# A change to a kernel

A Trainium2 kernel in Tile. Each change is traced through the code before it is run; then its result is given, and at the end why.

## The inputs

From the reference program:

~~~python
D_MODEL = 1024
BATCH = 1
SEQ = 1024
DEPTH = 1
HYENA_WIDTH = D_MODEL // 2
ATTN_WIDTH = D_MODEL - HYENA_WIDTH
ATTN_HEAD_DIM = 64
ATTN_HEADS = ATTN_WIDTH // (2 * ATTN_HEAD_DIM)
IN_WIDTH = 3 * HYENA_WIDTH + 3 * ATTN_WIDTH
FILTER_EMB_DIM = 33
FILTER_ORDER = 64
FILTER_TARGET = 1e-2
FILTER_FAST_DECAY_PCT = 0.3
FILTER_SLOW_DECAY_PCT = 1.5
D_FF = 4 * D_MODEL
ROPE_THETA = 10000.0
Q_BLOCK = 128
NORM_EPS = 1e-6
SUBLN_EPS = 1e-5
kernel_name = 'hybrid_hyena_diffattn_encoder_block'
F32 = jnp.float32
_first_inputs = setup_inputs
_narrow_inputs = setup_inputs
~~~

The reference program's inputs, by name, type and shape:

~~~text
x: float32 [1, 1024, 1024]
attn_pre_gain: float32 [1, 1024]
attn_post_gain: float32 [1, 1024]
w_in: float32 [1, 1024, 3072]
conv_w: float32 [1, 3, 1536]
conv_b: float32 [1, 1536]
filt_w1: float32 [1, 33, 64]
filt_b1: float32 [1, 64]
filt_w2: float32 [1, 64, 64]
filt_b2: float32 [1, 64]
filt_w3: float32 [1, 64, 64]
filt_b3: float32 [1, 64]
filt_w4: float32 [1, 64, 1024]
filt_freq: float32 [1, 64]
filt_bias: float32 [1, 512]
lam_q1: float32 [1, 64]
lam_k1: float32 [1, 64]
lam_q2: float32 [1, 64]
lam_k2: float32 [1, 64]
subln_gain: float32 [1, 128]
w_out: float32 [1, 1024, 1024]
mlp_pre_gain: float32 [1, 1024]
mlp_post_gain: float32 [1, 1024]
w_up: float32 [1, 1024, 4096]
w_down: float32 [1, 4096, 1024]
~~~

## The kernel

This version passes the check below. Parts that the changes do not touch are left out, as marked.

~~~python
import math
import concourse.bass as bass
import concourse.tile as tile
from concourse import mybir
from concourse.masks import make_identity
from concourse._compat import with_exitstack
F32 = mybir.dt.float32
F32R = mybir.dt.float32r
I32 = mybir.dt.int32
AF = mybir.ActivationFunctionType
ALU = mybir.AluOpType
AX = mybir.AxisListType
PSUM = bass.MemoryType.PSUM
P = 128
D = 1024
L = 1024
KT = D // P
# ... lines 18 to 57 left out
def encoder_block(ctx, tc, a, out):
# ... lines 59 to 61 left out
    V = nc.vector
    G = nc.gpsimd
    cp = ctx.enter_context(tc.tile_pool(name="cp", bufs=1))
    sm = ctx.enter_context(tc.tile_pool(name="sm", bufs=4))
    S = ctx.enter_context(tc.tile_pool(name="S", bufs=1))
    ps = ctx.enter_context(tc.tile_pool(name="ps", bufs=1, space=PSUM))
    turn = [0]
    NBUF = {"A": 32, "B": 12, "W": 6, "T": 8, "U": 6}
    def slot(tag, shape, dt, name):
        return S.tile(shape, dt, tag=tag, bufs=NBUF[tag], name=name)
    def bank(name, tag=None):
# ... lines 73 to 75 left out
        return ps.tile([P, 512], F32, tag=tag, bufs=2 if tag == "t" else 1, name=name)
    def bank2(name):
        return ps.tile([P, 1024], F32, tag="b2", bufs=2, name=name)
    def f32(t):
        return t.bitcast(F32)
    def rsqrt(v, n, name):
        r = sm.tile([P, n], F32, tag=f"rs_r{n}", bufs=2, name=name + "_r")
        h = sm.tile([P, n], F32, tag=f"rs_h{n}", bufs=2, name=name + "_h")
        t = sm.tile([P, n], F32, tag=f"rs_t{n}", bufs=2, name=name + "_t")
        V.tensor_scalar(out=r.bitcast(I32), in0=v.bitcast(I32), scalar1=-0.5, scalar2=1597463007.0,
                        op0=ALU.mult, op1=ALU.add)
        V.tensor_scalar(out=h, in0=v, scalar1=-0.5, scalar2=None, op0=ALU.mult)
# ... lines 88 to 96 left out
    def mean_rstd(ssq, n, name):
        v = sm.tile([P, n], F32, tag="rs_v", name=name + "_v")
        r = sm.tile([P, n], F32, tag="rs_r", name=name + "_r")
        t = sm.tile([P, n], F32, tag="rs_t", name=name + "_t")
        act(out=t, in_=ssq, func=AF.Sqrt, scale=1.0 / D, bias=eps_t)
        V.tensor_scalar(out=v, in0=ssq, scalar1=-0.5 / D, scalar2=-0.5 * EPS, op0=ALU.mult, op1=ALU.add)
        V.reciprocal(out=r, in_=t)
        if n == 1:
            V.scalar_tensor_tensor(out=t, in0=r, scalar=v, in1=r, op0=ALU.mult, op1=ALU.mult)
        else:
            V.tensor_tensor(out=t, in0=r, in1=r, op=ALU.mult)
            V.tensor_tensor(out=t, in0=t, in1=v, op=ALU.mult)
        V.scalar_tensor_tensor(out=r, in0=t, scalar=1.5, in1=r, op0=ALU.add, op1=ALU.mult)
        return r
# ... lines 111 to 114 left out
            (G if eng == "P" else V).tensor_copy(out=out, in_=in_)
    def less(eng, out, in_, hi):
        (G if eng == "P" else V).tensor_tensor(out=out, in0=in_, in1=f32(hi), op=ALU.subtract)
# ... lines 118 to 126 left out
    ov = out[0].rearrange("(p j) d -> j p d", j=8)
    xs = []
    def load_x(i):
        xt = slot("T", [P, D], F32, f"x{i}")
        nc.sync.dma_start(out=xt, in_=xv[i])
        xs.append(xt)
# ... lines 133 to 138 left out
    def load_rows():
# ... lines 140 to 142 left out
        for n, nm in enumerate(("filt_b1", "filt_b2", "filt_b3", "filt_freq")):
# ... lines 144 to 152 left out
        V.tensor_copy(out=to, in_=colp[:, 0:n])
# ... lines 154 to 159 left out
    def col_raw(w, c, name, tag="W"):
# ... lines 161 to 163 left out
    def col_split(raw, name, tag="W"):
# ... lines 165 to 171 left out
    def col_weights(w, c, name, tag="W"):
# ... lines 173 to 175 left out
    def pair_raw(t, pr):
        c0 = 1536 + 512 * t + 256 * pr
        raws = []
        for kh in range(2):
            raw = slot("W", [P, 4, 256], F32, f"wq{t}{pr}{kh}_raw")
            nc.sync.dma_start(out=raw, in_=a["w_in"][0].rearrange("(k p) n -> p k n", p=P)[:, 4 * kh:4 * kh + 4, c0:c0 + 256])
            raws.append(raw.rearrange("p k (g z j) -> p z (k g) j", z=2, j=32))
        return raws
    def pair_split(raws, t, pr, z):
        hi = slot("W", [P, KT, P], F32R, f"wq{t}{pr}{z}_hi")
        lo = slot("W", [P, KT, P], F32R, f"wq{t}{pr}{z}_lo")
# ... lines 187 to 191 left out
    def project_k(c, hf, k):
# ... lines 193 to 197 left out
        for n, (w, s) in enumerate(((hi, 0), (hi, 1), (lo, 0))):
# ... lines 199 to 209 left out
    def square(i):
        xn[i] = slot("U" if i < 4 else "B", [P, D], F32, f"xn{i}")
        act(out=xn[i], in_=xs[i], func=AF.Square, accum_out=ssq[:, i:i + 1])
    def normalize(i0, n):
        r = mean_rstd(ssq[:, i0:i0 + n], n, f"n1_{i0}")
        for i in range(n):
            V.tensor_scalar(out=xn[i0 + i], in0=xs[i0 + i], scalar1=r[:, i:i + 1], scalar2=None, op0=ALU.mult)
    def norm1_t(hf, k):
        tp = bank(f"n1t{hf}_{k}")
        for i in range(4):
            nc.tensor.transpose(out=tp[:, i * P:(i + 1) * P], in_=xn[4 * hf + i][:, k * P:(k + 1) * P], identity=ident)
        hi = slot("A", [P, 512], F32R, f"hT{k}_{hf}_0")
        lo = slot("A", [P, 512], F32R, f"hT{k}_{hf}_1")
        act(out=hi, in_=tp, func=AF.Identity, scale=pre_gain(k))
        V.scalar_tensor_tensor(out=lo, in0=tp, scalar=pre_gain(k), in1=f32(hi), op0=ALU.mult, op1=ALU.subtract)
# ... lines 225 to 281 left out
    def load_fwd():
        for j in range(4):
            t = slot("B", [P, 2, 2, 2, P], F32R, f"fw{j}")
            G.dma_start(out=t.rearrange("p a b c k -> p (a b c k)"), in_=a["c_fwd"][j])
            fwd.append(t)
    SLOT = [((0, 2, 1, 3)[j % 4], j // 4) for j in range(8)]
    def dft(pt, col, j, cs, rhs):
        for n, (s, o) in enumerate(((0, 0), (0, 1), (1, 0))):
            mm(out=pt[:, col:col + 256], lhsT=fwd[j // 2][:, j % 2, cs, s, :], rhs=rhs(j, o), start=(n == 0), stop=(n == 2))
    RE, IM = slice(0, 256), slice(256, 512)
    ADD, SUB, MUL = ALU.add, ALU.subtract, ALU.mult
    def tt(eng, out, x, y, op):
        (G if eng == "P" else V).tensor_tensor(out=out, in0=x, in1=y, op=op)
# ... lines 295 to 307 left out
    def eight(direct, crossed, nm, E):
# ... lines 309 to 354 left out
        V.scalar_tensor_tensor(out=oo[:, 0, RE], in0=cr1[0], scalar=-1.0, in1=a1[:, RE], op0=MUL, op1=SUB)
# ... lines 356 to 359 left out
        for n, sg in enumerate((-HALF, HALF)):
            V.scalar_tensor_tensor(out=ny[:, n, :], in0=oo[:, n, :], scalar=sg, in1=ey[:, n, :], op0=MUL, op1=ADD)
        for n, sg in enumerate((HALF, -HALF)):
            V.scalar_tensor_tensor(out=ey[:, n, :], in0=oo[:, n, :], scalar=sg, in1=ey[:, n, :], op0=MUL, op1=ADD)
        yield ny, ey
    def filter_mlp():
# ... lines 366 to 392 left out
        V.tensor_tensor(out=wsd[:, 0, :], in0=w4[:, 0, :], in1=w4[:, 1, :], op=ALU.add)
        V.tensor_tensor(out=wsd[:, 1, :], in0=w4[:, 0, :], in1=w4[:, 1, :], op=ALU.subtract)
# ... lines 395 to 397 left out
        hs = [sm.tile([P, 512], F32R, tag="gr", bufs=2, name=f"h3{g}") for g in range(2)]
        hl = slot("B", [P, 512], F32R, "h3l")
        for g in range(2):
            own, other = slice(64 * g, 64 * g + 64), slice(64 - 64 * g, 128 - 64 * g)
# ... lines 402 to 405 left out
    def filter_spectrum(hf):
        dec = []
        for i in range(2):
            t = slot("T", [P, 4, 256], F32, f"dec{hf}_{i}")
            nc.sync.dma_start(out=t, in_=a["c_decay"][4 * i:4 * i + 4, :, hf * 256:hf * 256 + 256].rearrange("t p c -> p t c"))
            dec.append(t)
# ... lines 412 to 414 left out
        for i in range(8):
            g, n0 = i // 4, (i % 4) * P
            pt = bank(f"hsp{hf}_{i}")
            own = slice(64 * g, 64 * g + 64)
# ... lines 419 to 429 left out
        nm = f"g{hf}"
# ... lines 431 to 443 left out
    def conv_unit(hf, uv):
        c0, nm = hf * 256, f"u{hf}"
        bk, cp_ = {}, {}
        def fetch(j, copy=None):
# ... lines 448 to 450 left out
            if copy:
                cp_[j] = sm.tile([P, 512], F32, tag="gr", bufs=2, name=f"{copy}{j}{nm}")
# ... lines 453 to 460 left out
        def filters(kt):
            out = []
            for m in range(2):
                g = slot("T", [P, 2, 2, 256], F32, f"G{m}{nm}{kt}")
                nc.sync.dma_start(out=g.rearrange("p s c n -> p s (c n)"), in_=g_dram[hf][2 * kt + m])
                out.append(g)
# ... lines 467 to 511 left out
        V.scalar_tensor_tensor(out=oo[:, 0, RE], in0=cr1[0], scalar=-1.0, in1=a1[:, RE], op0=MUL, op1=SUB)
# ... lines 513 to 520 left out
        for o_, sgs in ((ny, (-HALF, HALF)), (ey, (HALF, -HALF))):
            for n, sg in enumerate(sgs):
                V.scalar_tensor_tensor(out=o_[:, n, :], in0=oo[:, n, :], scalar=sg, in1=ey[:, n, :], op0=MUL, op1=ADD)
# ... lines 524 to 527 left out
        nm = f"u{hf}{kt}"
# ... lines 529 to 545 left out
        V.tensor_tensor(out=ab[:, 0, :], in0=y0, in1=y1, op=ALU.add)
        yield T512
        V.tensor_tensor(out=ab[:, 1, :], in0=y2, in1=y3, op=ALU.add)
        yield T512
        V.tensor_tensor(out=df[:, 0, :], in0=y0, in1=y1, op=ALU.subtract)
        yield T512
        V.tensor_tensor(out=df[:, 1, 0:256], in0=y3[:, 256:512], in1=y2[:, 256:512], op=ALU.subtract)
        yield T256
        V.tensor_tensor(out=df[:, 1, 256:512], in0=y2[:, 0:256], in1=y3[:, 0:256], op=ALU.subtract)
# ... lines 555 to 564 left out
    for step in ORDER:
# ... lines 566 to 571 left out
        else:
            convs[step] = short_conv(step, "U", f"sc{step}")
            if step >= 8:
                x1c = convs[step - 4]
                V.tensor_tensor(out=x1c, in0=x1c, in1=convs[step], op=ALU.mult)
                uvT.append(x1c)
    uv = [[slot("B", [P, 2, HW], F32R, f"uv{j}_{s}") for s in range(2)] for j in range(4)]
    def turn_uv():
        order = (4, 0, 6, 2, 5, 1, 7, 3)
        tps = {}
        def turn(j):
            tp = tps[j] = bank(f"uvt{j}")
            for c in range(4):
                nc.tensor.transpose(out=tp[:, c * P:(c + 1) * P], in_=uvT[c][:, j * P:(j + 1) * P], identity=ident)
            act(out=uv[SLOT[j][0]][0][:, SLOT[j][1], :], in_=tp, func=AF.Copy)
        turn(order[0])
        for n, j in enumerate(order):
# ... lines 589 to 597 left out
    def turned_by(t, out, pt, table):
        if t == 0:
            V.scalar_tensor_tensor(out=out, in0=pt, scalar=DH ** -0.5, in1=table, op0=MUL, op1=MUL)
        else:
            V.tensor_tensor(out=out, in0=pt, in1=table, op=MUL)
# ... lines 603 to 606 left out
    def step_pe(us):
        clock["PE"] += us
        while beside and clock["DVE"] < clock["PE"]:
            try:
                clock["DVE"] += next(beside[0])
            except StopIteration:
                beside.pop(0)
# ... lines 614 to 622 left out
    def rotary_a(t, pr, pa):
        nm = f"{t}{pr}"
        ac, as_ = (slot("U", [P, L], F32, f"a{x}{nm}") for x in "cs")
# ... lines 626 to 629 left out
    def rotary_b(t, pr, pb, ac, as_):
        nm = f"{t}{pr}"
        bs, bc = (slot("U", [P, L], F32, f"b{x}{nm}") for x in "sc")
# ... lines 633 to 635 left out
        for z, (x_, y_, op) in enumerate(((ac, bs, SUB), (bc, as_, ADD))):
# ... lines 637 to 640 left out
            for s_, half in enumerate((hi, lo)):
                (nc.scalar, nc.gpsimd)[s_].dma_start(
                    out=qk_dram[t][2 * pr:2 * pr + 2, :, s_, 32 * z:32 * z + 32, :].rearrange("h c j l -> (h c) j l"), in_=f32(half))
    with tc.manual_schedule(engines=MAN):
# ... lines 645 to 659 left out
        for n, (t, pr) in enumerate(todo):
# ... lines 661 to 668 left out
        for c in range(4):
            stream(c, {4: [lambda: x0_next(c + 1)]} if c < 3 else {})
            o = short_conv(c, "U", f"x0_{c}")
            vector(3.0)
            nc.sync.dma_start(out=x0_dram[c], in_=o)
        while beside:
            step_pe(1.0)
    vv = {}
    def v_weights(pr):
        ws = []
        for kh in range(2):
# ... lines 680 to 682 left out
            ws.append(col_split_as(raw, nm, "B", [P, 4, 256], ELV[pr]))
# ... lines 684 to 702 left out
    wv.append(v_weights(1))
# ... lines 704 to 725 left out
    def inverse_split(j, hf):
# ... lines 727 to 738 left out
        else:
            sm_, df_ = (IM, RE) if j == 1 else (RE, IM)
            sd = sm.tile([P, 512], F32, tag="gr", bufs=2, name=f"sd{j}{hf}")
# ... lines 742 to 744 left out
            if j == 1:
                V.scalar_tensor_tensor(out=q, in0=sd, scalar=HALF, in1=ra, op0=MUL, op1=ADD)
                yield
                V.scalar_tensor_tensor(out=ra, in0=sd, scalar=-HALF, in1=ra, op0=MUL, op1=ADD)
            else:
                for z, sg in ((RE, -HALF), (IM, HALF)):
                    V.scalar_tensor_tensor(out=q[:, z], in0=sd[:, z], scalar=sg, in1=ra[:, z], op0=MUL, op1=ADD)
                    V.scalar_tensor_tensor(out=ra[:, z], in0=sd[:, z], scalar=-sg, in1=ra[:, z], op0=MUL, op1=ADD)
# ... lines 753 to 774 left out
    for n, nm in enumerate(("lam_q1", "lam_k1", "lam_q2", "lam_k2")):
# ... lines 776 to 779 left out
        V.tensor_tensor(out=lprod[:, n, :], in0=lamv[:, 2 * n, :], in1=lamv[:, 2 * n + 1, :], op=ALU.mult)
    V.tensor_reduce(out=lsum, in_=lprod, axis=AX.X, op=ALU.add)
# ... lines 782 to 784 left out
    V.tensor_tensor(out=nlam, in0=lexp[:, 1:2], in1=lexp[:, 0:1], op=ALU.subtract)
    V.tensor_scalar(out=nlam, in0=nlam, scalar1=LAM_INIT, scalar2=None, op0=ALU.subtract)
    stacks = {}
    def load_stacks(hd):
        even = hd % 2 == 0
        for c in range(2):
            q = slot("W" if even else "T", [P, L], F32R, f"stQ{hd}{c}")
            k = slot("W" if even else "B", [P, L], F32R, f"stK{hd}{c}")
# ... lines 793 to 795 left out
            k = slot("W" if even else "T", [P, L], F32R, f"stk{hd}{c}")
# ... lines 797 to 799 left out
    def score(n):
        hd, qt = divmod(n, 8)
        nm = f"{hd}_{qt}"
        if qt == 0:
            soft[hd, "r0"] = sm.tile([P, 8], F32, tag="r0s", name=f"r0s{hd}")
        soft["m", n] = sm.tile([P, 2], F32, tag="nmax", name="nm" + nm)
        soft["r", n] = sm.tile([P, 2], F32, tag="r1", name="r1" + nm)
        soft["s", n] = [bank2(f"s{e}_{nm}") for e in range(2)]
        qs = slice(qt * P, qt * P + P)
        halves = [slice(kh * 512, kh * 512 + 512) for kh in range(2)]
        for e in range(2):
            for z, part in enumerate("Kk"):
# ... lines 812 to 814 left out
    def exponential(n, e):
        hd, qt = divmod(n, 8)
        nmax = soft["m", n]
        V.tensor_reduce(out=nmax[:, e:e + 1], in_=soft["s", n][e], axis=AX.X, op=ALU.max, negate=True)
        pc = slot("U", [P, L], F32, f"p{e}_{n}")
        act(out=pc, in_=soft["s", n][e], func=AF.Exp, bias=nmax[:, e:e + 1],
            accum_out=soft[hd, "r0"][:, qt:qt + 1] if e == 0 else soft["r", n][:, 0:1])
# ... lines 822 to 824 left out
        V.reciprocal(out=r1[:, 1:2], in_=r1[:, 0:1])
# ... lines 826 to 828 left out
        V.scalar_tensor_tensor(out=r1[:, 1:2], in0=r1[:, 1:2], scalar=nlam, in1=soft[hd, "r0"][:, qt:qt + 1],
                               op0=ALU.mult, op1=ALU.mult)
    def mix(n):
        pp, r1 = [soft["p", n, e] for e in range(2)], soft["r", n]
        V.scalar_tensor_tensor(out=pp[0], in0=pp[1], scalar=r1[:, 1:2], in1=pp[0], op0=ALU.mult, op1=ALU.add)
# ... lines 834 to 842 left out
    def values(n):
        h, i = divmod(n, 4)
        hd = h // 2
        if i == 0:
            soft["ov", h] = bank(f"o{h}", "o")
            if h % 2 == 0:
                soft["ss", hd] = sm.tile([P, 8], F32, tag="oss", name=f"oss{hd}")
        wt = soft["wt", n]
        for k in range(KT):
            mm(out=soft["ov", h][:, i * P:(i + 1) * P], lhsT=wt[:, k // 4, (k % 4) * P:(k % 4) * P + P],
               rhs=vv[hd // 2, k // 4][:, k % 4, (hd % 2) * P:(hd % 2) * P + P], start=(k == 0), stop=(k == 7))
    def values_out(n):
# ... lines 855 to 857 left out
        osb, op = soft["o", h], soft["ov", h]
        act(out=osb[:, 1, i * P:(i + 1) * P], in_=op[:, i * P:(i + 1) * P], func=AF.Square,
            accum_out=soft["ss", h // 2][:, 4 * (h % 2) + i:4 * (h % 2) + i + 1])
        if i == 3:
            act(out=osb[:, 0, :], in_=op, func=AF.Copy)
    def norm_scale(hd, hfs):
        n, c0 = 4 * len(hfs), 4 * hfs[0]
        v = sm.tile([P, n], F32, tag=f"rs_v{n}", bufs=2, name=f"vsl{hd}{c0}")
        r0s = soft[hd, "r0"][:, c0:c0 + n]
        V.scalar_tensor_tensor(out=v, in0=r0s, scalar=SUB_EPS, in1=r0s, op0=ALU.mult, op1=ALU.mult)
        yield
        V.scalar_tensor_tensor(out=v, in0=soft["ss", hd][:, c0:c0 + n], scalar=1.0 / P, in1=v, op0=ALU.mult, op1=ALU.add)
        yield
        r = yield from rsqrt(v, n, f"sl{hd}{c0}")
        for z, hf in enumerate(hfs):
# ... lines 873 to 879 left out
    def norm_t(h):
        tp = soft["ot", h] = bank(f"ot{h}", "x")
        for i in range(4):
            nc.tensor.transpose(out=tp[:, i * P:(i + 1) * P], in_=soft["o", h][:, 1, i * P:(i + 1) * P], identity=ident)
    def norm_hi(h):
# ... lines 885 to 887 left out
        act(out=ycat[4 + hd][hf][0], in_=soft["ot", h], func=AF.Copy, scale=sub8)
    def norm_lo(h):
        yd = ycat[4 + h // 2][h % 2]
        V.scalar_tensor_tensor(out=yd[1], in0=soft["ot", h], scalar=sub8, in1=f32(yd[0]), op0=MUL, op1=SUB)
    wo = {}
    def out_weights(k, eng):
        tag = "WWWBBUUU"[k]
        wo[k] = [slot(tag, [P, D], F32R, f"wo{k}{s}") for s in range(2)]
        hi, lo = wo[k]
        for h_ in range(2):
            sl = slice(h_ * 512, h_ * 512 + 512)
            raw = sm.tile([P, 512], F32, tag="gr", bufs=2, name=f"wo_raw{k}{h_}")
            nc.sync.dma_start(out=raw, in_=a["w_out"][0, k * P:(k + 1) * P, sl])
            rounded(eng[0], hi[:, sl], raw)
            less(eng[1], lo[:, sl], raw, hi[:, sl])
# ... lines 903 to 906 left out
    def out_product(i, cs):
# ... lines 908 to 910 left out
        for c in cs:
            for n, (s, o) in enumerate(((0, 0), (0, 1), (1, 0))):
                for mh in range(2):
                    sl = slice(mh * 512, mh * 512 + 512)
                    mm(out=mixed[i][:, sl], lhsT=ycat[c][hf][s][:, q0:q0 + P], rhs=wo[c][o][:, sl],
# ... lines 916 to 918 left out
    def at(n, fn, *args):
        plan.setdefault(n, []).append((fn, args))
# ... lines 921 to 933 left out
    def finish(fn, *args):
        for _ in slow.pop((fn, args), ()):
# ... lines 936 to 940 left out
    def second_half(j, hf):
        for _ in halves.pop((j, hf)):
# ... lines 943 to 950 left out
    for i, n in enumerate(VSTEP):
# ... lines 952 to 973 left out
    for k, n in enumerate(WSTEP):
# ... lines 975 to 1014 left out
    gb1 = cp.tile([P, D], F32, tag="gb1", name="gb1")
    nc.sync.dma_start(out=gb1, in_=a["attn_post_gain"].broadcast_to([P, D]))
    gb2 = cp.tile([P, D], F32, tag="gb2", name="gb2")
    nc.sync.dma_start(out=gb2, in_=a["mlp_pre_gain"].broadcast_to([P, D]))
    SINGLE = ("tt", "ox")
    x1_dram = [tc.dram_tile([P, D], F32, name=f"x1d{i}") for i in range(8)]
    h2T = [None] * 8
    res, junks, turned = {}, {}, {}
    def post_load(i):
        xt = slot("T", [P, D], F32, f"xr{i}")
        nc.sync.dma_start(out=xt, in_=xv[i])
        res[i] = (xt, slot("B", [P, D], F32, f"mt{i}"), sm.tile([P, 2], F32, tag="sq", name=f"sq{i}"))
    def post_square(i):
        xt, t, sq = res[i]
        junk = sm.tile([P, D], mybir.dt.bfloat16, tag="gr", bufs=2, name=f"ms{i}")
        junks[i] = junk
        act(out=junk, in_=mixed[i], func=AF.Square, accum_out=sq[:, 0:1])
        V.tensor_tensor(out=t, in0=mixed[i], in1=gb1, op=ALU.mult)
        r = mean_rstd(sq[:, 0:1], 1, f"pn{i}")
        V.scalar_tensor_tensor(out=xt, in0=t, scalar=r, in1=xt, op0=ALU.mult, op1=ALU.add)
        nc.sync.dma_start(out=x1_dram[i], in_=xt)
    def post_norm(i):
        xt, t, sq = res[i]
        act(out=junks[i], in_=xt, func=AF.Square, accum_out=sq[:, 1:2])
        V.tensor_tensor(out=t, in0=xt, in1=gb2, op=ALU.mult)
        r = mean_rstd(sq[:, 1:2], 1, f"n2{i}")
        V.tensor_scalar(out=t, in0=t, scalar1=r, scalar2=None, op0=ALU.mult)
# ... lines 1042 to 1055 left out
    def x_tiles(nm, dt=F32R):
        return [slot("A", [P, 512], dt, f"x{nm}{k}") for k in range(4)]
    def x_tiles2(nm, tag, dt=F32R):
        ts = [slot(tag, [P, 2, 512], dt, f"x{nm}{z}") for z in range(2)]
        return [ts[k // 2][:, k % 2, :] for k in range(4)]
    def norm2_split(i):
        q = slice((i % 4) * P, (i % 4) * P + P)
# ... lines 1063 to 1074 left out
        b12 = sm.tile([P, 512], F32, tag="gr", bufs=2, name=f"b12{i}")
# ... lines 1076 to 1105 left out
    WTAG = {"A11": "W", "A12": "W", "A22": "W", "S1": "B", "S2": "B", "S3": "B", "S4": "T"}
# ... lines 1107 to 1121 left out
    def up_raws(p):
        uraw[p] = []
        for z in range(2):
            raw = slot("U", [P, 4, 256], F32, f"wur{p}{z}")
            nc.sync.dma_start(out=raw, in_=a["w_up"][0].rearrange("(k p) n -> p k n", p=P)[:, 4 * z:4 * z + 4, p * 256:p * 256 + 256])
            uraw[p].append(raw)
    def block(p, n):
        return uraw[p][int(n[2]) - 1][:, :, (int(n[1]) - 1) * P:int(n[1]) * P]
    def piece(p, n):
        t = slot("W" if n == "S4" and p < 2 else WTAG[n], [P, 2, 4, P], F32R, f"w{n}_{p}")
# ... lines 1132 to 1151 left out
    def product(p, m, out):
        w, x = wp[p, WOF[m]], XB[XOF[m]]
        for k in range(4):
            for n, (s_, o) in enumerate(((0, 0), (0, 1), (1, 0))):
# ... lines 1156 to 1158 left out
        V.scalar_tensor_tensor(out=c, in0=c, scalar=0.0, in1=c, op0=ALU.max, op1=ALU.mult)
    def store(f, t, h=None):
        sl = slice(0, L) if h is None else slice(512 * h, 512 * h + 512)
        nc.gpsimd.dma_start(out=gd[f][:, sl], in_=t)
# ... lines 1163 to 1171 left out
    def early_sum(p):
        if p >= 4:
            if p not in early:
                early[p] = sm.tile([P, 512], F32, tag="gr", bufs=2, name=f"gc{p}")
# ... lines 1176 to 1179 left out
    def rows1(p):
        if p not in gts:
            gts[p] = [slot("U", [P, 2, 512], F32, f"ga{p}"), None]
# ... lines 1183 to 1195 left out
        V.tensor_tensor(out=c, in0=y, in1=c, op=ADD)
# ... lines 1197 to 1209 left out
        V.tensor_tensor(out=c, in0=bx[p], in1=c, op=ADD)
        squared(c)
    def m4(p):
# ... lines 1213 to 1215 left out
        V.tensor_tensor(out=c, in0=xbank(p), in1=c, op=MUL)
# ... lines 1217 to 1220 left out
        V.tensor_tensor(out=c, in0=bx[p], in1=c, op=ADD)
        squared(c)
        if p < EARLY:
            store(2 * p, c, 1)
        elif p < SG:
            store(2 * p, rows1(p).rearrange("p h n -> p (h n)"))
    def row_sums(p):
        if p < SG:
            return
        (a11, a21), (a12, a22) = ([t[:, h, :] for h in range(2)] for t in (rows1(p), rows2(p)))
        gs = slot("B", [P, 2, 512], F32, f"gs{p}")
        g4 = slot("B", [P, 512], F32, f"g4{p}")
        V.tensor_tensor(out=gs[:, 0, :], in0=a21, in1=a22, op=ADD)
        V.tensor_tensor(out=a21, in0=a11, in1=a21, op=SUB)
        V.tensor_tensor(out=gs[:, 1, :], in0=gs[:, 0, :], in1=a11, op=SUB)
        V.tensor_tensor(out=g4, in0=a12, in1=gs[:, 1, :], op=SUB)
        store(2 * p, rows1(p).rearrange("p h n -> p (h n)"))
        nc.gpsimd.dma_start(out=gsd[p][:, 0:2, :], in_=gs)
        nc.gpsimd.dma_start(out=gsd[p][:, 2, :], in_=g4)
    PC = 4
    NCH = NP // PC
    SEQ = [(c, m) for c in range(NCH) for m in ((1, 2, 6, 5, 3, 7, 4) if c == NCH - 1 else (1, 2, 6, 5, 7, 3, 4))]
    DOF = {1: ("A11", "B11"), 2: ("A12", "B21"), 3: ("S4", "B22"), 4: ("A22", "T4"), 5: ("S1", "T1"), 6: ("S2", "T2"), 7: ("S3", "T3")}
    SUMS = {0: (("S1", "A21", ADD, "A22", None), ("S2", "S1", SUB, "A11", None),
                ("T1", "B12", SUB, "B11", "B11"), ("T2", "B22", SUB, "T1", None)),
            1: (("S4", "A12", SUB, "S2", "A12"),),
            2: (("S3", "A11", SUB, "A21", "A21"), ("T3", "B22", SUB, "B12", "B12")),
            3: (("T4", "B21", SUB, "T2", "B21"),)}
    ACC = {1: "C11", 2: "C11", 6: "C12", 3: "C12", 5: "C22", 7: "C22", 4: "C21"}
    blk, dp, acc, dbank = {}, {}, {}, {}
    def down_raws(p, z):
        far = z == 1 and p % PC >= 2
        g = slot("B" if far else "U", [P, 2, 512], F32, f"dg{p}{z}")
        nc.sync.dma_start(out=g.rearrange("p h n -> p (h n)"), in_=gd[2 * p + z])
        w = slot("B" if far else "W", [P, 2, 512], F32, f"dw{p}{z}")
        nc.sync.dma_start(out=w.rearrange("p h n -> p (h n)"), in_=a["w_down"][0, (2 * p + z) * P:(2 * p + z + 1) * P, :])
        for h in range(2):
            blk[p, "S3" if (z, h) == (0, 1) and p >= SG else f"A{h + 1}{z + 1}"] = g[:, h, :]
            blk[p, f"B{z + 1}{h + 1}"] = w[:, h, :]
    def load_sums(p, ns):
        if p >= SG:
            for n in ns:
                nm = ("S1", "S2", "S4")[n]
                t = blk[p, nm] = slot("A", [P, 512], F32, f"d{nm}{p}")
                nc.sync.dma_start(out=t, in_=gsd[p][:, n, :])
    def down_sums(p, n):
        for to, x, op, y, over in SUMS.get(n, ()):
            if to[0] == "S" and p >= SG:
                continue
            out_ = blk[p, over] if over else slot("A", [P, 512], F32, f"d{to}{p}")
            V.tensor_tensor(out=out_, in0=blk[p, x], in1=blk[p, y], op=op)
            blk[p, to] = out_
    def down_split(p, m):
        for nm, tag in zip(DOF[m], "TB"):
            t = slot(tag, [P, 2, 512], F32R, f"dp{nm}{p}")
            dp[p, nm] = t[:, 0, :], t[:, 1, :]
            act(out=t[:, 0, :], in_=blk[p, nm], func=AF.Copy)
            less("V", t[:, 1, :], blk[p, nm], t[:, 0, :])
    def down_bank(c, m, tp):
        if m in (1, 4, 6, 7):
            if (c, "x", tp) not in dbank:
                dbank[c, "x", tp] = bank(f"dx{c}{tp}", "ttox"[tp])
            return dbank[c, "x", tp]
        k = "y" if m == 2 else "z"
        if (c, k, tp % 2) not in dbank:
            dbank[c, k, tp % 2] = bank2(f"d{k}{c}{tp % 2}")
        return dbank[c, k, tp % 2][:, 512 * (tp // 2):512 * (tp // 2) + 512]
    def down_mm(c, m, j, tp):
        p = PC * c + j
        g, w = (dp[p, n] for n in DOF[m])
        for n, (s_, o) in enumerate(((0, 0), (0, 1), (1, 0))):
            mm(out=down_bank(c, m, tp), lhsT=g[s_][:, tp * P:tp * P + P], rhs=w[o],
               start=(m in (1, 2, 5) and j == 0 and n == 0), stop=(j == PC - 1 and n == 2), skip_group_check=m in (3, 4, 6, 7))
    def down_out(c, m, tp):
        nm = ACC[m]
        first = (nm, tp) not in acc
        if first:
            acc[nm, tp] = slot("A", [P, 512], F32, f"ya{nm}{tp}")
        y = acc[nm, tp]
        if first:
            nc.scalar.copy(out=y, in_=down_bank(c, m, tp))
# ... lines 1302 to 1334 stand in the diff
            post_load(i)
            if i not in mixed:
                out_product(i, range(KT))
            if i == 4:
                fr[0] = first_weights(0, "B")
            if i == 6:
                fr[1] = first_weights(1, "B")
            if i == 7:
                for p in (2, 3):
                    fr[p] = first_weights(p, "W")
                fr[4] = first_weights(4, "B")
                up_raws(0)
                fr[5] = first_weights(5, "B")
                first_split(1, fr[1], "A")
            back = range(2) if i == 2 else (i - 1,) if i > 2 else ()
            for b in back:
                norm2_t(b)
            post_square(i)
            if i == 7:
                norm2_split(6)
            post_norm(i)
            if i < 7:
                for b in back:
                    norm2_split(b)
            if i == 5:
                first_split(0, fr[0], "B")
        up_raws(1)
        m1(0)
        first_split(2, fr[2], "W", "V")
        m2(0)
        m1(1)
        norm2_t(7)
        norm2_split(7)
        m2(1)
        first_split(3, fr[3], "W", "V")
        m1(2)
        x_second()
        m2(2)
        first_split(4, fr[4], "B", "V")
        x_split("T1")
        m1(3)
        m2(3)
        first_split(5, fr[5], "B", "V")
        m1(4)
        direct(0, "A22")
        sums(0)
        split(0, "S1")
        m2(4)
        x_split("T2")
        m1(5)
        split(0, "S2")
        m2(5)
        x_split("T3")
        split(0, "S3")
        m5(0)
        direct(1, "A22")
        sums(1)
        m6(0)
        split(1, "S1")
        split(1, "S2")
        x_split("B22")
        split(1, "S3")
        split(0, "S4")
        up_raws(2)
        m7(0)
        m5(1)
        x_fourth()
        m6(1)
        m3(0)
        x_split("T4")
        direct(2, "A22")
        sums(2)
        split(2, "S1")
        m7(1)
        split(2, "S2")
        split(1, "S4")
        up_raws(3)
        m4(0)
        for p in range(2, EARLY):
            m5(p)
            split(p, "S3")
            if p + 1 == EARLY:
                direct(p + 1, "A11")
                direct(p + 1, "A12")
            direct(p + 1, "A22")
            sums(p + 1)
            m6(p)
            if p + 1 < EARLY:
                split(p + 1, "S1")
            m3(p - 1)
            split(p, "S4")
            up_raws(p + 2)
            m7(p)
            if p + 1 < EARLY:
                split(p + 1, "S2")
            m4(p - 1)
        for p in range(EARLY, NP):
            more = p + 1 < NP
            if more and p > EARLY:
                up_raws(p + 1)
            m1(p)
            if not more:
                for z in range(2):
                    for j in range(PC):
                        down_raws(j, z)
            split(p, "S2")
            if p < NP - 1:
                m4(p - 1)
                split(p, "S1")
                m2(p)
            else:
                split(p, "S1")
                m2(p)
                m4(p - 1)
            split(p, "S3")
            m3(p - 1)
            row_sums(p - 1)
            split(p, "S4")
            m6(p)
            if more:
                direct(p + 1, "A11")
            else:
                down_split(0, 1)
            m5(p)
            if more:
                direct(p + 1, "A12")
            else:
                down_split(1, 1)
            m7(p)
            if more:
                direct(p + 1, "A22")
                sums(p + 1)
        down_split(2, 1)
        m3(NP - 1)
        down_split(3, 1)
        m4(NP - 1)
        row_sums(NP - 1)
    gb3 = cp.tile([P, D], F32, tag="gb1", name="gb3")
    nc.sync.dma_start(out=gb3, in_=a["mlp_post_gain"].broadcast_to([P, D]))
    with tc.manual_schedule(engines=MAN):
        for n, (c, m) in enumerate(SEQ):
            idx = n % 7
            wide = c == NCH - 1 and idx >= 3
            for j in range(PC):
                if wide:
                    for j2 in range(PC):
                        down_mm(c, m, j2, j)
                else:
                    for tp in range(4):
                        down_mm(c, m, j, tp)
                if n + 1 < len(SEQ):
                    c2, m2_ = SEQ[n + 1]
                    down_split(PC * c2 + j, m2_)
                    down_sums(PC * c + j, idx)
                    if c + 1 < NCH and idx in (3, 5):
                        down_raws(PC * c + PC + j, (idx - 3) // 2)
                        if idx == 5:
                            load_sums(PC * c + PC + j, (0, 1))
# ... lines 1493 to 1504 stand in the diff
    u = (u + 0x7FF + ((u >> 12) & 1)) & ~np.uint64(0xFFF)
    return u.astype(np.uint32).view(np.float32)
def _constants():
    import numpy as np
    f4 = np.float32
    tau = (8 * np.arange(P)[None, :] + np.arange(8)[:, None]).reshape(-1)
    th = 2.0 * np.pi / 2048.0
    kk = np.arange(P)
    def parts(m):
        hi = _round12(m)
        return np.stack([hi, _round12(m - hi.astype(np.float64))])
    fwd = np.zeros((4, P, 2, 2, 2, P), f4)
    for j in range(8):
        ang = th * np.outer(8 * np.arange(P) + j, kk + 0.5)
        for cs, m in enumerate((np.cos(ang), np.sin(ang))):
            fwd[j // 2, :, j % 2, cs] = parts(m).transpose(1, 0, 2)
    inv = np.zeros((4, P, 2, 2, P), f4)
    for j in range(8):
        ang = th * np.outer(kk + 0.5, 8 * np.arange(P) + j)
        for cs, m in enumerate((np.cos(ang), np.sin(ang))):
            inv[j % 4, :, j // 4, cs] = m
    bands = 16
    t = np.linspace(0.0, 1.0, L, dtype=f4)[:, None]
    w = f4(2.0 * math.pi / L) * np.arange(L, dtype=f4)[:, None]
    f = np.linspace(1e-4, bands - 1, bands, dtype=f4)[None, :]
    fw = (f * w).astype(f4)
    z = np.concatenate([t, np.cos(fw), -np.sin(fw)], axis=-1).astype(f4)[tau]
    zt = np.zeros((P, 512), f4)
    zt[0:33] = z[0:512].T
    zt[64:97] = z[512:1024].T
    max_decay = math.log(1e-2) / 0.3
    min_decay = math.log(1e-2) / 1.5
    deltas = np.linspace(min_decay, max_decay, HW, dtype=f4)[None, :]
    dec = np.exp(-t * np.abs(deltas)).astype(f4)[tau].reshape(8, P, HW)
    invf = (f4(10000.0) ** (-np.arange(0, DH, 2, dtype=f4) / f4(DH))).astype(f4)
    ang = (np.arange(L, dtype=f4)[:, None] * invf[None, :]).astype(f4)[tau].T
    co, si = np.cos(ang), np.sin(ang)
    rope = np.stack([np.concatenate([co] * 4), np.concatenate([si] * 4)]).astype(f4)
    return {"c_fwd": fwd.reshape(4, P, 1024), "c_inv": inv.reshape(4, P, 512), "c_z": zt,
            "c_decay": dec, "c_rope": rope}
_INS = ["x", "attn_pre_gain", "attn_post_gain", "w_in", "conv_w", "conv_b", "filt_w1", "filt_b1", "filt_w2", "filt_b2",
        "filt_w3", "filt_b3", "filt_w4", "filt_freq", "filt_bias", "lam_q1", "lam_k1", "lam_q2", "lam_k2", "subln_gain",
        "w_out", "mlp_pre_gain", "mlp_post_gain", "w_up", "w_down"]
def kernel(**inputs):
    import numpy as np
    import concourse.bacc as bacc
    from concourse.bass_utils import run_bass_kernel_spmd
    nc = bacc.Bacc("TRN2", target_bir_lowering=False, num_devices=1)
    arrays, args = {}, {}
    host = {n: np.ascontiguousarray(inputs[n]) for n in _INS}
    host.update(_constants())
    for name, v in host.items():
        arrays[f"in_{name}_dram"] = v
        args[name] = nc.dram_tensor(f"in_{name}_dram", v.shape, mybir.dt.from_np(v.dtype), kind="ExternalInput").ap()
    out = nc.dram_tensor("out_0_dram", (1, L, D), F32, kind="ExternalOutput").ap()
    with tile.TileContext(nc, schedule_with_timeline_sim=True) as tc:
        encoder_block(tc, args, out)
    r = run_bass_kernel_spmd(nc, [arrays], core_ids=[0])
    return r.results[0]["out_0_dram"]
~~~

## The check

Each version is built for the chip and then run in the instruction-level simulator with its race detector on. The run must end, and the outputs must be finite and agree with the reference within bounds. A version can fail by a data race, a semaphore race, a deadlock, NaN or inf, wrong values, a read of memory that it has not written, or a refusal by the build. The simulator fills memory that was never written with NaN and refuses most reads of bytes that still belong to an earlier tile. Tile gives a tile its slot at its first write; tiles of one tag take their slots in the order in which the code first writes them, while other ready work may be reordered; a deadlock over slots is found when the kernel is built.

## Change 1, to the kernel above

~~~diff
--- before.py
+++ after.py
@@ -1302,33 +1302,36 @@
         else:
             V.tensor_tensor(out=y, in0=down_bank(c, m, tp), in1=y, op=ADD)
         if c == NCH - 1 and m in (3, 7, 4):
-            if m == 3:
-                half_out(tp, 0, acc["C11", tp])
-            half_out(tp + (0 if m == 3 else 4), int(nm[2]) - 1, y)
-    fin, whole = {}, []
-    def half_out(i, mh, y):
-        first = i not in fin
-        if first:
-            xt = slot("W", [P, D], F32, f"xo{i}")
-            nc.sync.dma_start(out=xt, in_=x1_dram[i])
-            fin[i] = xt, slot("U", [P, D], F32, f"ot{i}"), sm.tile([P, 4], F32, tag="sq", name=f"so{i}")
-        xt, t, sq = fin[i]
-        sl = slice(mh * 512, mh * 512 + 512)
-        junk = sm.tile([P, 512], F32, tag="gr", bufs=2, name=f"os_{i}{mh}")
-        act(out=junk, in_=y, func=AF.Square, accum_out=sq[:, mh:mh + 1])
-        V.tensor_tensor(out=t[:, sl], in0=y, in1=gb3[:, sl], op=MUL)
-        if not first:
-            whole.append(i)
-    def rows_out():
-        for i in whole:
-            xt, t, sq = fin[i]
-            V.tensor_tensor(out=sq[:, 2:3], in0=sq[:, 0:1], in1=sq[:, 1:2], op=ADD)
-            r = mean_rstd(sq[:, 2:3], 1, f"on{i}")
+            squares.append((tp + (0 if m == 3 else 4), int(nm[2]) - 1, y))
+    GROUP = {0: (0, 1), 1: (0, 1), 2: (2, 3), 3: (2, 3), 4: (4, 5), 5: (4, 5), 6: (6,), 7: (7,)}
+    sqs, xfin, done = {}, {}, {}
+    squares, gains = [], []
+    def square_halves():
+        while squares:
+            i, mh, y = squares.pop(0)
+            g = GROUP[i]
+            if g not in sqs:
+                sqs[g] = sm.tile([P, 2, 2], F32, tag="sq", name=f"so{i}")
+            if i not in xfin:
+                xfin[i] = slot("W", [P, D], F32, f"xo{i}")
+                nc.sync.dma_start(out=xfin[i], in_=x1_dram[i])
+            junk = sm.tile([P, 512], F32, tag="gr", bufs=2, name=f"os_{i}{mh}")
+            act(out=junk, in_=y, func=AF.Square, accum_out=sqs[g][:, mh, i - g[0]:i - g[0] + 1])
+            gains.append((i, mh, y))
+    def gain_halves():
+        while gains:
+            i, mh, y = gains.pop(0)
+            V.tensor_tensor(out=y, in0=y, in1=gb3[:, mh * 512:mh * 512 + 512], op=MUL)
+            done[i, mh] = y
+    def rows_out(g):
+        n, sq = len(g), sqs[g]
+        V.tensor_tensor(out=sq[:, 0, 0:n], in0=sq[:, 0, 0:n], in1=sq[:, 1, 0:n], op=ADD)
+        r = mean_rstd(sq[:, 0, 0:n], n, f"on{g[0]}")
+        for z, i in enumerate(g):
             for h in range(2):
                 s2 = slice(h * 512, h * 512 + 512)
-                V.scalar_tensor_tensor(out=xt[:, s2], in0=t[:, s2], scalar=r, in1=xt[:, s2], op0=MUL, op1=ADD)
-                nc.sync.dma_start(out=ov[i][:, s2], in_=xt[:, s2])
-        whole.clear()
+                V.scalar_tensor_tensor(out=xfin[i][:, s2], in0=done[i, h], scalar=r[:, z:z + 1], in1=xfin[i][:, s2], op0=MUL, op1=ADD)
+                nc.sync.dma_start(out=ov[i][:, s2], in_=xfin[i][:, s2])
     with tc.manual_schedule(engines=MAN | {ET.Pool}):
         fr = {}
         for i in range(8):
@@ -1493,12 +1496,20 @@
                     if idx == 0:
                         load_sums(PC * c + j, (2,))
                 if wide:
-                    rows_out()
+                    if m == 5:
+                        squares.append((j, 0, acc["C11", j]))
+                    square_halves()
                     down_out(c, m, j)
+                    gain_halves()
+                    if m == 4 and j < 3:
+                        rows_out(((0, 1), (2, 3), (4, 5))[j])
             if not wide:
                 for tp in range(4):
                     down_out(c, m, tp)
-        rows_out()
+        square_halves()
+        rows_out((6,))
+        gain_halves()
+        rows_out((7,))
 def _round12(x):
     import numpy as np
     u = np.ascontiguousarray(x, np.float32).view(np.uint32).astype(np.uint64)
~~~

### Trace

1. The diff in order.
 - Hunk 1a: in `down_out`, the last-chunk branch no longer calls `half_out`. It appends (row, half, y) to `squares`.
 - Hunk 1b: `half_out` and the old `rows_out` go. `square_halves` now does the ACT squares into `sqs[g]` (pool `sm`, tag "sq", shape [P,2,2], one tile per group) and loads `xfin[i]` (tag "W"). Its junk goes to tag "gr", bufs 2.
 - Hunk 1c: `gain_halves` multiplies y in place by `gb3` on Vector. The "U" tiles `ot` are gone.
 - Hunk 1d: `rows_out(g)` works on a group, with n of 1 or 2.
 - Hunk 2: the wide loop calls `square_halves`, `down_out`, `gain_halves`, then `rows_out` for three groups in the m = 4 pass. The tail handles rows 6 and 7.

2. Which halves arrive when. D_FF = 4096 gives 32 row tiles, hence 16 pairs, so `PC = 4` gives `NCH = 4`. The last chunk runs `(1, 2, 6, 5, 3, 7, 4)` and `wide` holds from idx 3, so for m = 5, 3, 7, 4.
 - m = 5, j: `squares.append((j, 0, acc["C11", j]))`, squared in the same trip. C11 gets its last addition at m = 2, so it is final.
 - m = 3, tp: C12 gives row tp, half 1, queued by `down_out` and squared one trip later.
 - m = 7, tp: C22 gives row tp+4, half 1, also one trip later.
 - m = 4, tp: C21 gives row tp+4, half 0, one trip later; the last is done in the tail.

3. Are the values in place before `rows_out` reads them?
 - Group (0,1) at m = 4, j = 0: `done[0,1]` and `done[1,1]` were set during m = 3, and the halves 0 during m = 5.
 - Group (4,5) at m = 4, j = 2: (5,0) is queued at j = 1, then squared and gained at j = 2 before `rows_out`.
 - Tail: (6,0) is done at j = 3. (7,0) is squared first, and gained before `rows_out((7,))`.
 Every name exists and each half has one writer before the read.

4. Operands. `accum_out=sqs[g][:, mh, i - g[0]:i - g[0] + 1]` is [P,1] fp32 in SBUF. With n = 2, `mean_rstd` takes its `else` branch of two plain `tensor_tensor`, so v is never used as a [P,2] scalar. `r[:, z:z + 1]` is [P,1]. For the groups of one, column 0 alone is written and `0:n` reads column 0 alone. Is y overwritten by the gain before the square has read it? The tracked write-after-read on y makes the Vector gain wait for the ACT square. The arithmetic matches the old form: t = y·gb3, then t·r + x.

5. Slots of tag "sq". `sm` is made with `bufs=4`, and `sqs[g] = sm.tile([P, 2, 2], F32, tag="sq", ...)` gives no `bufs`, so there are four slots. `GROUP` has five distinct groups: (0,1), (2,3), (4,5), (6,), (7,). First writes in code order:
 - `so0`: m = 5, j = 0, square of (0,0).
 - `so2`: m = 5, j = 2, square of (2,0).
 - `so4`: m = 7, j = 1, square of (4,1).
 - `so6`: m = 7, j = 3, square of (6,1).
 - `so7`: m = 4, j = 0, square of (7,1), which `down_out` queued at m = 7, tp = 3.
 Has any of the first four tiles been released by then? A tile is released after its last accessor. The last accessors of `so0` are in `rows_out((0, 1))`: the `tensor_tensor` on `sq`, then the Sqrt ACTIVATE and the `tensor_scalar` in `mean_rstd`. That call stands under `if m == 4 and j < 3`, in the very trip m = 4, j = 0, but after `square_halves()`, `down_out` and `gain_halves()`. `so2`, `so4` and `so6` are read later still. So at the fifth first write all four slots are held.

6. Can the release run ahead of the square? The issue order written for the trip m = 4, j = 0 is:
 - ACT: square of (7,1) into `so7`; later the Sqrt of group (0,1) reading `so0`.
 - Vector: the `down_out` add; the gain of (7,1); then `tensor_tensor` on `so0` and the rest of `rows_out`.
 The square of (7,1) waits for the slot of `so0`. On ACT that slot needs the Sqrt standing behind the square. On Vector the gain of (7,1) overwrites y and so waits for the square, while the `so0` readers stand behind the gain. The Trainium skill states that the ACT and Vector queues are strict FIFO, so once the order is fixed neither queue can step over its waiting head.

7. Is the order fixed? The block is under `tc.manual_schedule(engines=MAN)`. The definition of `MAN` is among the lines left out. It is joined elsewhere as `MAN | {ET.Pool}`, so Pool is an engine it lacks, and the code balances a Vector "clock" against PE inside such a block. Holding either ACT or Vector in written order is enough to close the cycle: ACT by square before Sqrt, Vector by gain before the sum of `so0`. Only if both were free could the scheduler lift `rows_out((0, 1))` above the square.

8. The removed code as a count check. The old `half_out` made one "sq" tile per row, eight in all. Rows 0 to 3 were complete at m = 3, and the old `rows_out()` in the next trip retired each. At m = 7, j = 0, `rows_out()` ran before `down_out`, so rows 4 to 7 reused slots already released, with at most four live. The new code defers every group to m = 4, so the constant 4, enough before, is now one short.

9. Tag "W" has six slots and eight `xo` tiles. `xo6` is loaded at m = 7, j = 3 while `xo0` lives until `rows_out((0, 1))`. The load is a sync DMA, and nothing on ACT or Vector waits for `xfin[6]` before `rows_out((6,))`. If SP is free to order its work, this closes; if it is also manual, it is a second cycle, since the output DMAs of rows 0 and 1 would stand behind the load. Tag "gr" has two junk slots, each written by one square and released at once, so it closes.

10. Weighing. Data flow, operands and indices hold. The fault met first is the fifth "sq" tile: its first write on ACT needs a slot that only later ACT and Vector instructions free, and those stand behind it. With ACT or Vector in written order, the slot cycle should be found at the build. The remaining doubt is the unseen content of `MAN`. The forecast is a deadlock over slots.

Verdict before the run: it deadlocks (chance of passing: 5 in 100).

### Result

The version deadlocked.

~~~text
DeadlockException: Deadlock detected!
Tile xo6_10663 (needed by I-10664, InstDMACopy from kernel.py::1317) is waiting for a slot of tag 'W' of pool 'S' (bufs=6); all of that tag's slots are held by xo0_10405, xo1_10431, xo2_10457, xo3_10482, xo4_10614, xo5_10638.
Tile so7_10681 (needed by I-10685, InstActivation from kernel.py::1319) is waiting for a slot of tag 'sq' of pool 'sm' (bufs=4); all of that tag's slots are held by so0_10404, so2_10456, so4_10613, so6_10662.
If the tiles on a line above must be live at the same time, raise bufs= for their tag or give some of them another tag.
  line 1571, in kernel: with tile.TileContext(nc, schedule_with_timeline_sim=True) as tc:
~~~

## Trying a fix

Steps 5 and 6 found the `so7` cycle: `sq` has four slots, held by `so0`, `so2`, `so4`, `so6`. Step 9 saw `xo6` wait on `W`'s six, `xo0` to `xo5`. Retiring rows 0 and 1 before `xo6`'s load serves both.

~~~diff
--- before.py
+++ after.py
@@ -1502,6 +1502,7 @@
                     down_out(c, m, j)
                     gain_halves()
-                    if m == 4 and j < 3:
-                        rows_out(((0, 1), (2, 3), (4, 5))[j])
+                    due = {(7, 1): (0, 1), (4, 1): (2, 3), (4, 2): (4, 5)}.get((m, j))
+                    if due:
+                        rows_out(due)
             if not wide:
                 for tp in range(4):
~~~

Rows 0 and 1 have all four halves squared and gained by m = 3, j = 2, so `rows_out((0, 1))` at m = 7, j = 1 reads finished data. It frees `so0` before `so7`, and `xo0` and `xo1` before `xo6` and `xo7`, in written order. No space is added. The remaining risk is a hidden fault after this point, such as older `W` tiles released late; their last splits precede these loads, so a pass is likely. Chance of passing: 90 in 100.

The patched version passed the check.

The run confirms that retiring rows 0 and 1 at m = 7, j = 1 clears both waits; the patched version was not run on a chip. It does not show whether a larger `sq` alone would have failed. This cures the fault without adding a slot, and gives up only the (0,1) group's place in the m = 4 pass.

"their last splits precede these loads" holds for `xo6` and `xo7`, not for `xo0` to `xo3`: T3's splits stand in the m = 3 trips, after those loads.

## Why change 1 failed

The rule is in the message: tiles that must be live together need that many slots. Where they need not be, the release of an old tile must not wait, through an ordered queue or a chain of dependencies, for the first write that takes its slot.

The earlier kernel kept this for "W" as well as "sq": its `rows_out()` stored each of rows 0 to 3 in the trip after that row was complete, before rows 6 and 7 asked for slots.

The build stops while the instructions are being ordered, so no program exists and nothing reaches a chip.

The trace in hindsight. Steps 5 and 6 decided it, and the message bears out their holders and their waiter.

Step 8 is false in "The new code defers every group to m = 4": `rows_out((6,))` and `rows_out((7,))` run after the loop. Its count of one slot short still holds.

Step 7 rested on `MAN`, which is left out; the result settles that the order was held firmly enough, not which engine held it. Step 9's W shortage was real and is listed, but whether the sync queue makes it an independent cycle stays open, since the patched version removes both waits at once. Step 10 calls the fifth "sq" tile the fault met first, but the starved load of `xo6` stands earlier in the code and the message lists it first. The number of chunks in step 2 rested on an inferred `NP`.

To carry over. When a change moves the last use of a tile later or a first write earlier, list each tag's first writes in code order and count the tiles still live at each against `bufs`. Where they exceed it, ask whether the release of every holder stands behind the waiting write, through an ordered queue or a chain of dependencies.
